# A change to a kernel

A Trainium2 kernel in Tile. Each change is traced through the code before it is run; then its result is given, and at the end why.

## The inputs

From the reference program:

~~~python
D_MODEL = 1024
BATCH = 1
SEQ = 512
DEPTH = 2
DA_HEADS = 4
DA_QK_DIM = 64
DA_V_DIM = 2 * DA_QK_DIM
RET_HEADS = 4
RET_QK_DIM = 64
RET_V_DIM = 64
RET_CHUNK = 128
SC_WIDTH = 256
SC_GROUPS = 4
CONV_W = 3
D_FF = 2816
REL_BUCKETS = 32
REL_MAX_DIST = 128
ROPE_THETA = 10000.0
Q_BLOCK = 128
EPS = 1e-6
N_BRANCH = 3
DA_QK_W = DA_HEADS * 2 * DA_QK_DIM
DA_V_W = DA_HEADS * DA_V_DIM
RET_QK_W = RET_HEADS * RET_QK_DIM
RET_V_W = RET_HEADS * RET_V_DIM
IN_SPLITS = (DA_QK_W, DA_QK_W, DA_V_W,
             RET_QK_W, RET_QK_W, RET_V_W, RET_V_W,
             SC_WIDTH, SC_WIDTH, SC_WIDTH,
             N_BRANCH * D_MODEL)
IN_WIDTH = 2 * DA_QK_W + DA_V_W + 2 * RET_QK_W + 2 * RET_V_W + 3 * SC_WIDTH + N_BRANCH * D_MODEL
kernel_name = "hybrid_gated_diffattn_retention_shortconv"
_drawn_inputs = setup_inputs
def setup_inputs(seed: int = 0) -> dict:
    key = jax.random.key(seed)
    ks = jax.random.split(key, 24)
    f32 = jnp.float32
    nrm = lambda k, shape, s: jax.random.normal(k, shape, f32) * s
    gain = lambda k, shape: 1.0 + 0.05 * jax.random.normal(k, shape, f32)
    return {
        "x": nrm(ks[0], (BATCH, SEQ, D_MODEL), 1.0),
        "rel_bias": nrm(ks[1], (REL_BUCKETS, DA_HEADS), 0.5),
        "norm_mix_g": gain(ks[2], (DEPTH, D_MODEL)),
        "w_in": nrm(ks[3], (DEPTH, D_MODEL, IN_WIDTH), D_MODEL ** -0.5),
        "b_gate": nrm(ks[4], (DEPTH, N_BRANCH * D_MODEL), 0.02),
        "da_q_norm_g": gain(ks[5], (DEPTH, DA_QK_DIM)),
        "da_k_norm_g": gain(ks[6], (DEPTH, DA_QK_DIM)),
        "da_lambda": nrm(ks[7], (DEPTH, 4, DA_QK_DIM), 0.1),
        "da_subln_g": gain(ks[8], (DEPTH, DA_V_DIM)),
        "ret_norm_g": gain(ks[9], (DEPTH, RET_V_DIM)),
        "sc_conv_w": nrm(ks[10], (DEPTH, CONV_W, SC_WIDTH), CONV_W ** -0.5),
        "sc_conv_b": nrm(ks[11], (DEPTH, SC_WIDTH), 0.02),
        "w_branch_da": nrm(ks[12], (DEPTH, DA_V_W, D_MODEL), DA_V_W ** -0.5),
        "w_branch_ret": nrm(ks[13], (DEPTH, RET_V_W, D_MODEL), RET_V_W ** -0.5),
        "w_branch_sc": nrm(ks[14], (DEPTH, SC_WIDTH, D_MODEL), SC_WIDTH ** -0.5),
        "w_out": nrm(ks[15], (DEPTH, D_MODEL, D_MODEL), 0.5 * D_MODEL ** -0.5),
        "norm_ffn_g": gain(ks[16], (DEPTH, D_MODEL)),
        "w_ffn_in": nrm(ks[17], (DEPTH, D_MODEL, 2 * D_FF), D_MODEL ** -0.5),
        "ffn_conv_w": nrm(ks[18], (DEPTH, CONV_W, D_FF), CONV_W ** -0.5),
        "ffn_conv_b": nrm(ks[19], (DEPTH, D_FF), 0.02),
        "w_ffn_out": nrm(ks[20], (DEPTH, D_FF, D_MODEL), 0.5 * D_FF ** -0.5),
    }
def setup_inputs(seed=0):
    import zlib
    import numpy as np
    out = dict(_drawn_inputs(seed))
    spreads = {}
    factors = {'b_gate': 8.0,
     'da_q_norm_g': 3.538,
     'da_k_norm_g': 3.935,
     'da_subln_g': 3.94,
     'ret_norm_g': 4.405,
     'sc_conv_b': 7.136,
     'ffn_conv_b': 7.273}
    for name, (base, spread) in spreads.items():
        noise = np.random.default_rng([zlib.crc32(name.encode()), seed]).standard_normal(out[name].shape)
        drawn = base * np.exp(spread * noise) if base else spread * noise
        out[name] = __import__('jax').numpy.asarray(drawn.astype(out[name].dtype))
    for name, factor in factors.items():
        out[name] = (out[name] * factor).astype(out[name].dtype)
    return out
~~~

## The kernel

This version passes the check below.

~~~python
import math
from contextlib import ExitStack
import numpy as np
import concourse.bass as bass
import concourse.tile as tile
from concourse import mybir
from concourse.masks import make_identity
from concourse._compat import with_exitstack
F32 = mybir.dt.float32
F32R = mybir.dt.float32r
I32 = mybir.dt.int32
AF = mybir.ActivationFunctionType
ALU = mybir.AluOpType
AX = mybir.AxisListType
PSUM = bass.MemoryType.PSUM
DRAM = bass.MemoryType.DRAM
P = 128
D = 1024
S = 512
DEPTH = 2
KT = D // P
ST = S // P
H = 4
DFF = 2816
FT = DFF // P
GROUPS = (5, 9, 8)
AHEAD = (2, 1, 1)
EARLY = (2, 5)
HALF = S // 2
BUCKETS = 32
MAX_DIST = 128
EPS = 1e-6
BIG = 1.0e30
NTU = 30
STATS = 2
WARM = 11
SINGLE = 1
FILL = 80
SOME = 5
COVER = 3.9
DONE = object()
HL = 3
NN = 9
G_MIX, G_FFN, B_GATE, G_Q, G_K, G_SUB, G_RET = 0, 8, 16, 40, 41, 42, 43
SC_W, SC_B, FF_W, FF_B, NPAR = 44, 50, 52, 118, 140
@with_exitstack
def trunk(ctx, tc, xT, wr, wh, wt, wda, wret, wsc, wo, wf, w2, par, lamp, relb, onehot, mask, rope, gtab, out):
    nc = tc.nc
    V, A, G, T = nc.vector, nc.scalar, nc.gpsimd, nc.tensor
    cp = ctx.enter_context(tc.tile_pool(name="cp", bufs=1))
    wp = ctx.enter_context(tc.tile_pool(name="wp", bufs=3))
    tp = ctx.enter_context(tc.tile_pool(name="tp", bufs=1))
    sp = ctx.enter_context(tc.tile_pool(name="sp", bufs=4))
    ctx.enter_context(tc.tile_pool(name="edge", bufs=1, side="right")).tile([P, 8], F32, name="edge")
    phase = [None]
    pm = ctx.enter_context(tc.tile_pool(name="pm", bufs=4, space=PSUM))
    pa = ctx.enter_context(tc.tile_pool(name="pa", bufs=4, space=PSUM))
    dr = ctx.enter_context(tc.tile_pool(name="dr", bufs=1, space=DRAM))
    def temp(name, w=S):
        return tp.tile([P, w], F32, tag="s", name=name, bufs=6, padded_shape=[P, S])
    def gslot(name):
        return phase[0].tile([P, S], F32, tag="g", name=name, bufs=9)
    def pairN(name):
        return tp.tile([P, 2, S], F32R, tag="N", name=name, bufs=NN)
    def pairA(name, w=S):
        return phase[0].tile([P, 2, w], F32R, tag="aT", name=name, bufs=2, padded_shape=[P, 2, S])
    def slotX(name):
        return tp.tile([P, 2, S], F32R, tag="x", name=name, bufs=KT)
    def wide(name, dt=F32R):
        return tp.tile([P, ST, 256], dt, tag="N", name=name, bufs=NN)
    def run(steps):
        for _ in steps:
            pass
    def weave(first, second):
        due = 0.0
        for _ in first:
            due += COVER
            while due > 0.0:
                cost = next(second, None)
                if cost is None:
                    break
                due -= cost
        run(second)
    def staggered(tasks):
        t = 0
        while tasks:
            live = []
            for start, task in tasks:
                if start <= t and next(task, DONE) is DONE:
                    continue
                live.append((start, task))
            tasks = live
            t += 1
            yield
    def small(n, name):
        return sp.tile([P, n], F32, tag=f"s{n}", name=name, bufs=8)
    def main(name):
        return pm.tile([P, S], F32, tag="main", name=name)
    def aux(name):
        return pa.tile([P, S], F32, tag="aux", name=name)
    starting = [True]
    def ordered(i):
        if starting[0]:
            tc.keep_in_program_order(i)
        return i
    def load_w(src, name):
        n = int(np.prod(src.shape[1:]))
        with tc.high_priority():
            raw = wp.tile([P, n], F32, tag="raw", bufs=4, name="raw_" + name, padded_shape=[P, D])
            ordered(nc.sync.dma_start(raw if len(src.shape) == 2 else raw.rearrange("p (b n) -> p b n", b=src.shape[1]), src))
        return raw
    def split_w(raw, name):
        n = int(np.prod(raw.shape[1:]))
        with tc.high_priority():
            tag, bufs = ("", HL) if 2 * n > D else ("b", 2)
            hi, lo = [
                wp.tile([P, n], F32R, tag=t + tag, name=f"{t}_{name}", padded_shape=[P, D if n > D // 2 else D // 2], bufs=bufs)
                for t in ("hi", "lo")
            ]
            flat = len(raw.shape) == 2
            h, w = [t if flat else t.rearrange("p (b n) -> p b n", b=raw.shape[1]) for t in (hi, lo)]
            A.copy(h, raw)
            V.tensor_tensor(w, raw, h.bitcast(F32), ALU.subtract)
        return hi, lo
    def weights(src, name):
        return split_w(load_w(src, name), name)
    def mm3(o, a, b, start, stop, more=False, queue=False):
        for i, (p, q) in enumerate(((0, 0), (0, 1), (1, 0))):
            t = T.matmul(o, a[p], b[q], start=start and i == 0, stop=stop and i == 2, skip_group_check=more)
            if queue:
                tc.keep_in_program_order(t)
    def split(src, hi, lo, g=None):
        if g is None:
            A.copy(hi, src)
            V.tensor_tensor(lo, src, hi.bitcast(F32), ALU.subtract)
        else:
            A.activation(hi, src, AF.Copy, scale=g)
            V.scalar_tensor_tensor(lo, src, g, hi.bitcast(F32), ALU.mult, ALU.subtract)
        return hi, lo
    def split2(src, t, g=None):
        n = src.shape[-1]
        return split(src, t[:, 0, :n], t[:, 1, :n], g)
    ident = cp.tile([P, P], F32, name="ident")
    ones = cp.tile([P, P], F32, name="ones")
    cp.tile([P, FILL], F32, name="fill")
    x = [cp.tile([P, S], F32, name=f"x{k}") for k in range(KT)]
    mask_t = cp.tile([P, P], F32, name="mask_t")
    make_identity(nc, ident)
    G.memset(ones, 1.0)
    warm = cp.tile([P, 32], F32, name="warm")
    A.activation(warm[:, 0:1], ones[:, 0:1], AF.Tanh)
    ps = pa.tile([P, S], F32, tag="aux", name="ps_warm")
    for _ in range(WARM):
        T.matmul(ps[:, :P], ones, ones, start=True, stop=True)
    pars = [cp.tile([P, NPAR], F32, name=f"par{l}") for l in range(DEPTH)]
    with tc.high_priority():
        ordered(nc.sync.dma_start(pars[0], par[0]))
    def load_x(k):
        with tc.high_priority():
            ordered(nc.sync.dma_start(x[k], xT[:, k]))
    gtab_t = cp.tile([P, ST, 8], F32, name="gtab_t")
    def constants():
        for l in range(1, DEPTH):
            nc.sync.dma_start(pars[l], par[l])
        nc.sync.dma_start(gtab_t, gtab)
        nc.sync.dma_start(mask_t, mask)
    line = dr.tile([H, 640], F32, name="line")
    def biases():
        rb = cp.tile([BUCKETS + 1, 16], F32, name="rb")[:, :H]
        V.memset(rb[BUCKETS : BUCKETS + 1], -BIG)
        G.dma_start(rb[:BUCKETS], relb)
        for a, b in ((0, 512), (512, 640)):
            oh = temp(f"oh{a}", b - a)[: BUCKETS + 1]
            G.dma_start(oh, onehot[:, a:b])
            ps = aux(f"psb{a}")
            T.matmul(ps[:H, : b - a], rb, oh, start=True, stop=True)
            row = temp(f"line{a}", b - a)[:H]
            V.tensor_copy(row, ps[:H, : b - a])
            G.dma_start(line[:, a:b], row)
    pads = [cp.tile([P, S + 2], F32, name=f"pad{i}") for i in range(2)]
    for t in pads:
        G.memset(t[:, 0:2], 0.0)
    def rsqrt(f, v, n, name):
        t = sp.tile([P, n], F32, tag=f"nt{n}", name=f"nt{name}", bufs=2)
        V.tensor_scalar(t.bitcast(I32), v.bitcast(I32), 1, None, ALU.logical_shift_right)
        V.tensor_scalar(f.bitcast(I32), t.bitcast(I32), -1.0, float(0x5F3759DF), ALU.mult, ALU.add)
        for _ in range(3):
            V.scalar_tensor_tensor(t, f, -0.5, f, ALU.mult, ALU.mult)
            V.tensor_tensor(t, t, v, ALU.mult)
            V.scalar_tensor_tensor(f, t, 1.5, f, ALU.add, ALU.mult)
    def split_x(l, which, name, k):
        return split2(x[k], slotX(f"xs{k}{name}"), pars[l][:, which + k : which + k + 1])
    def norm_x(name):
        *_, last = norm_steps(name)
        return last
    pinned, turned, late = [False], [None], ExitStack()
    def begin(i):
        if pinned[0]:
            tc.keep_in_program_order(i)
        return i
    def norm_steps(name):
        ss = temp(f"ss{name}")
        A.activation(ss, x[0], AF.Square)
        for k in range(1, KT):
            sq = temp(f"sq{k}{name}")
            A.activation(sq, x[k], AF.Square)
            V.tensor_tensor(ss, ss, sq, ALU.add)
        ps = aux(f"pss{name}")
        for st in range(ST):
            i = T.matmul(ps[:, st : st + 1], ss[:, st * P : (st + 1) * P], ones[:, 0:1], start=True, stop=True)
            if not st:
                begin(i)
        yield i
        ms = small(4, f"ms{name}")
        V.tensor_scalar(ms, ps[:, 0:4], 1.0 / D, EPS, ALU.mult, ALU.add)
        r = sp.tile([P, 4], F32, tag="r", name=f"r{name}", bufs=2)
        rsqrt(r, ms, 4, name)
        pr = transposes(lambda st: r[:, st : st + 1].broadcast_to([P, P]), f"pr{name}")
        rB = sp.tile([P, S], F32, tag="rB", name=f"rB{name}", bufs=1)
        A.copy(rB, pr)
        yield r, rB
    def project(xg, ps, w, at=None, between=None):
        for k, xk in enumerate(xg):
            if k == at:
                pinned[0] = True
                late.enter_context(tc.issue_after(between().ins))
                pinned[0] = False
            sl = slice(k * P, (k + 1) * P)
            mm3(ps, (w[0][:, sl], w[1][:, sl]), xk, k == 0, k == len(xg) - 1)
    def rms_cols(sq, n, scale, name):
        ms = small(n, f"ms{name}")
        V.tensor_reduce(ms, sq, AX.X, ALU.add)
        V.tensor_scalar(ms, ms, scale, EPS, ALU.mult, ALU.add)
        f = small(n, f"f{name}")
        rsqrt(f, ms, n, name)
        return f
    def transposes(src, name):
        ps = aux(name)
        for st in range(ST):
            i = T.transpose(ps[:, st * P : (st + 1) * P], src(st), ident)
            if not st:
                begin(i)
        turned[0] = i
        return ps
    def conv(dst, padt, wcol, bcol):
        A.activation(dst, padt[:, 2 : S + 2], AF.Identity, bias=bcol, scale=wcol(2))
        V.scalar_tensor_tensor(dst, padt[:, 1 : S + 1], wcol(1), dst, ALU.mult, ALU.add)
        V.scalar_tensor_tensor(dst, padt[:, 0:S], wcol(0), dst, ALU.mult, ALU.add)
    def layer(l):
        with tc.tile_pool(name=f"mix{l}", bufs=1, reuse_waits="tile", side="right") as mp:
            phase[0] = mp
            mix(l, mp)
        with tc.tile_pool(name=f"ffn{l}", bufs=1, reuse_waits="tile", side="right") as fp:
            ffn(l, fp)
    def mix(l, mp):
        pt = pars[l]
        L = f"L{l}"
        klz = mp.tile([P, 2, S], F32R, name=f"klz{L}")
        state = mp.tile([P, 2, ST - 1, P], F32R, name=f"state{L}")
        qz = [mp.tile([P, ST, 2, P], F32R, name=f"qz{a}{L}") for a in range(2)]
        rope_t = mp.tile([P, 2, ST, 64], F32, name=f"rope{L}")
        bias_t = mp.tile([P, H, S], F32, name=f"bias{L}")
        G.memset(state.bitcast(F32), 0.0)
        G.memset(klz.bitcast(F32), 0.0)
        for t in qz:
            G.memset(t.bitcast(F32), 0.0)
        def back(h, n):
            at = bias_t[:, h, n - 1 : n]
            return bass.AP(at.tensor, at.offset, [at.ap[0], (-1, n)])
        def tables():
            at = line[:, 0:1]
            G.dma_start(bias_t, bass.AP(at.tensor, at.offset, [[1, P], [640, H], [1, S]]))
        lam_init = 0.8 - 0.6 * math.exp(-0.3 * l)
        xg = []
        if l:
            xg = [split_x(l, G_MIX, f"m{L}", k) for k in range(KT)]
        def natural(src, w, name, evacuate):
            ps = [main(f"pn{name}{st}")[:, :w] for st in range(ST)]
            for u in range(4):
                for ks in (((2 * u,), (2 * u + 1,)) if u < SINGLE and len(xg) < KT else ((2 * u, 2 * u + 1),)):
                    new = range(len(xg), max(len(xg), KT if ks[-1] == 5 else ks[-1] + 1))
                    for k in new:
                        load_x(k)
                    cols = slice((ks[0] % 2) * w, (ks[-1] % 2 + 1) * w)
                    raw = load_w(src[u, :, cols], f"n{name}{ks[0]}")
                    with tc.high_priority():
                        for k in new:
                            xg.append(split_x(l, G_MIX, f"m{L}", k))
                    hi, lo = split_w(raw, f"n{name}{ks[0]}")
                    if len(xg) == KT:
                        starting[0] = False
                    for st in range(ST):
                        cols = slice(st * P, (st + 1) * P)
                        for j, k in enumerate(ks):
                            sl = slice(j * w, (j + 1) * w)
                            mm3(
                                ps[st],
                                (xg[k][0][:, cols], xg[k][1][:, cols]),
                                (hi[:, sl], lo[:, sl]),
                                k == 0,
                                k == KT - 1,
                            )
                        if ks[-1] == KT - 1:
                            evacuate(st, ps[st])
                yield w / 100.0
        rr = []
        g8 = lambda t: t.rearrange("p (g d) -> p g d", d=64)
        def evacuate_rqk(st, ps):
            pre = temp(f"pre{st}{L}")
            V.tensor_tensor(g8(pre), g8(ps), rret[:, st].unsqueeze(2).broadcast_to([P, 8, 64]), ALU.mult)
            t = gslot(f"rr{st}{L}")
            tb = temp(f"tb{st}{L}")
            cs = rope_t[:, 0, st].unsqueeze(1).broadcast_to([P, 8, 64])
            sn = rope_t[:, 1, st].unsqueeze(1).broadcast_to([P, 8, 64])
            V.tensor_tensor(g8(t), g8(pre), cs, ALU.mult)
            V.tensor_tensor(g8(tb)[:, :, 0:32], g8(pre)[:, :, 32:64], sn[:, :, 0:32], ALU.mult)
            V.tensor_tensor(g8(tb)[:, :, 32:64], g8(pre)[:, :, 0:32], sn[:, :, 32:64], ALU.mult)
            V.tensor_tensor(t, t, tb, ALU.add)
            rr.append(t)
        first = natural(wr[l, 0], S, f"rqk{L}", evacuate_rqk)
        for _ in range(STATS):
            next(first)
        if not l:
            for _ in range(3 - STATS):
                next(first)
            constants()
        nc.sync.dma_start(rope_t, rope)
        r, rB = norm_x(f"m{L}")
        r2 = small(4, f"r2{L}")
        V.tensor_tensor(r2, r, r, ALU.mult)
        V.tensor_scalar(r2, r2, 1.0 / 64, None, ALU.mult)
        rh = small(4, f"rh{L}")
        V.tensor_scalar(rh, r, 0.5, None, ALU.mult)
        rqk = sp.tile([P, ST, 2, 2], F32, tag="rqk", name=f"rqk{L}", bufs=2)
        rb_ = r.unsqueeze(2).broadcast_to([P, ST, 2])
        V.tensor_scalar(rqk[:, :, 0], rb_, -0.125, None, ALU.mult)
        V.tensor_scalar(rqk[:, :, 1], rb_, 1.0, None, ALU.mult)
        rret = sp.tile([P, ST, 8], F32, tag="rret", name=f"rret{L}", bufs=2)
        V.tensor_tensor(rret, gtab_t, r.unsqueeze(2).broadcast_to([P, ST, 8]), ALU.mult)
        run(first)
        if not l:
            biases()
        tables()
        lpt = temp(f"lam{L}", 256).rearrange("p (a d) -> p a d", d=64)
        G.dma_start(lpt, lamp[l].partition_broadcast(P))
        lp = temp(f"lp{L}", 128).rearrange("p (a d) -> p a d", a=2)
        V.tensor_tensor(lp, lpt[:, 0::2], lpt[:, 1::2], ALU.mult)
        ls = small(2, f"ls{L}")
        V.tensor_reduce(ls, lp, AX.X, ALU.add)
        A.activation(ls, ls, AF.Exp)
        nlam = sp.tile([P, 1], F32, tag="nlam", name=f"nlam{L}", bufs=2)
        V.tensor_tensor(nlam, ls[:, 1:2], ls[:, 0:1], ALU.subtract)
        V.tensor_scalar(nlam, nlam, -lam_init, None, ALU.add)
        rv = [pairN(f"rv{b}{L}").rearrange("p a (s e) -> p a s e", s=2) for b in range(2)]
        sg = wide(f"sg{L}", F32)
        def evacuate_rvg(st, ps):
            A.activation(sg[:, st], ps[:, 256:512], AF.Tanh, scale=rh[:, st : st + 1])
            split(ps[:, 0:256], rv[st // 2][:, 0, st % 2], rv[st // 2][:, 1, st % 2], r[:, st : st + 1])
            V.scalar_tensor_tensor(sg[:, st], sg[:, st], 1.0, ps[:, 256:512], ALU.add, ALU.mult)
        run(natural(wr[l, 1], S, f"rvg{L}", evacuate_rvg))
        qkv = [None] * H
        def head_chunk(h):
            nat = wide(f"nat{h}{L}", F32)
            v = pairN(f"v{h}{L}")
            ms = small(16, f"msqk{h}{L}")
            def evacuate(st, ps):
                sl = slice(st * P, (st + 1) * P)
                A.copy(nat[:, st], ps[:, 0:256])
                A.activation(ps[:, 0:256], ps[:, 0:256], AF.Square)
                split(ps[:, 256:384], v[:, 0, sl], v[:, 1, sl], r[:, st : st + 1])
                V.tensor_reduce(ms[:, 4 * st : 4 * st + 4], g8(ps[:, 0:256]), AX.X, ALU.add)
            qkv[h] = nat, v
            yield from natural(wh[l, h], 384, f"h{h}{L}", evacuate)
            m4 = ms.rearrange("p (s g) -> p s g", g=4)
            V.tensor_tensor(m4, m4, r2.unsqueeze(2).broadcast_to([P, ST, 4]), ALU.mult)
            V.tensor_scalar(ms, ms, EPS, None, ALU.add)
            f = small(16, f"fqk{h}{L}")
            rsqrt(f, ms, 16, f"qk{h}{L}")
            yield 0.5
            V.tensor_tensor(f, f, rqk.rearrange("p s a b -> p (s a b)"), ALU.mult)
            n4 = nat.rearrange("p s (g d) -> p (s g) d", d=64)
            V.tensor_tensor(n4, n4, f.unsqueeze(2).broadcast_to([P, 16, 64]), ALU.mult)
        om = [None] * KT
        def attention(h):
            while not ready[h]:
                next(rest)
            nat, v = qkv[h]
            halves = slice(0, 64), slice(64, P)
            gq, gk = pt[:, G_Q : G_Q + 1], pt[:, G_K : G_K + 1]
            qs2, kh2 = pairN(f"q{h}{L}"), pairN(f"k{h}{L}")
            ps = transposes(lambda st: nat[:, st, 0:P], f"pt0{h}{L}")
            for m in range(2):
                a, b = halves[m], halves[1 - m]
                A.activation(qs2[a, m], ps[a], AF.Copy, scale=gq[a])
                V.scalar_tensor_tensor(qs2[b, m], ps[a], gq[a], qs2[a, m].bitcast(F32), ALU.mult, ALU.subtract)
            ps = transposes(lambda st: nat[:, st, P : 2 * P], f"pt1{h}{L}")
            for m in range(2):
                a, b = halves[m], halves[1 - m]
                A.activation(kh2[a, m], ps[a], AF.Copy, scale=gk[a])
                A.activation(kh2[b, m], ps[a], AF.Copy, scale=gk[a])
                V.scalar_tensor_tensor(klz[a, m], ps[a], gk[a], kh2[a, m].bitcast(F32), ALU.mult, ALU.subtract)
            yield
            yield
            o = mp.tile([P, S], F32, tag="o", name=f"o{h}{L}", bufs=2)
            zs = sp.tile([P, 4], F32, tag="zs", name=f"zs{h}{L}", bufs=2)
            ms = sp.tile([P, 4], F32, tag="mso", name=f"mso{h}{L}", bufs=2)
            st_ = [{} for _ in range(ST)]
            def scores(i):
                W = (i + 1) * P
                nm = f"{h}{i}{L}"
                qs = slice(i * P, (i + 1) * P)
                z = small(2, f"z{nm}")
                e = []
                pS2 = [aux(f"pS{m}{nm}") for m in range(2)]
                for m in range(2):
                    T.matmul(pS2[m][:, :W], qs2[:, m, qs], kh2[:, m, :W], start=True, stop=False)
                    T.matmul(pS2[m][:, :W], qs2[:, m, qs], klz[:, m, :W], start=False, stop=True)
                for m, pS in enumerate(pS2):
                    s_ = temp(f"s{m}{nm}", W)
                    mn = small(1, f"mn{m}{nm}")
                    V.tensor_tensor_reduce(s_, pS[:, :W], back(h, W), 1.0, 3.0e38, ALU.add, ALU.min, mn)
                    A.activation(s_, s_, AF.Exp, bias=mn, scale=-1.0, accum_out=z[:, m : m + 1])
                    e.append(s_)
                st_[i].update(z=z, e=e)
            def combine(i):
                z, e = st_[i]["z"], st_[i]["e"]
                c = small(2, f"c{h}{i}{L}")
                V.reciprocal(c, z)
                V.tensor_copy(zs[:, i : i + 1], c[:, 0:1])
                V.scalar_tensor_tensor(c[:, 1:2], c[:, 1:2], nlam, z[:, 0:1], ALU.mult, ALU.mult)
                V.scalar_tensor_tensor(e[0], e[1], c[:, 1:2], e[0], ALU.mult, ALU.add)
            def turn(i):
                W = (i + 1) * P
                e = st_[i]["e"]
                pT = aux(f"pT{h}{i}{L}")
                for J in range(i + 1):
                    T.transpose(pT[:, J * P : (J + 1) * P], e[0][:, J * P : (J + 1) * P], ident)
                st_[i]["a"] = split2(pT[:, :W], pairA(f"aT{h}{i}{L}"))
            def values(i):
                if i % 2 == 0:
                    st_[0]["po"] = aux(f"po{i}{h}{L}").rearrange("p (i a e) -> p i a e", i=2, a=2)
                oi = st_[0]["po"][:, i % 2]
                ah, al = st_[i]["a"]
                qs = slice(i * P, (i + 1) * P)
                for J in range(i + 1):
                    js = slice(J * P, (J + 1) * P)
                    T.matmul(oi, ah[:, js], v[:, :, js], start=J == 0, stop=False)
                    T.matmul(oi[:, 0], al[:, js], v[:, 0, js], start=False, stop=J == i)
                A.copy(o[:, qs], oi[:, 0])
                V.tensor_tensor(o[:, qs], o[:, qs], oi[:, 1], ALU.add)
                A.activation(oi[:, 0], o[:, qs], AF.Square, scale=zs[:, i : i + 1], accum_out=ms[:, i : i + 1])
            for t in range(ST + 1):
                if t < ST:
                    scores(t)
                if t:
                    turn(t - 1)
                yield
                if t < ST:
                    combine(t)
                if t:
                    values(t - 1)
                yield
            V.tensor_scalar(ms, ms, 1.0 / P, EPS, ALU.mult, ALU.add)
            f = small(4, f"fo{h}{L}")
            rsqrt(f, ms, 4, f"o{h}{L}")
            V.scalar_tensor_tensor(f, f, 1.0 - lam_init, zs, ALU.mult, ALU.mult)
            V.tensor_tensor(
                o.rearrange("p (g d) -> p g d", d=P),
                o.rearrange("p (g d) -> p g d", d=P),
                f.unsqueeze(2).broadcast_to([P, 4, P]),
                ALU.mult,
            )
            yield
            yield
            ps = transposes(lambda st: o[:, st * P : (st + 1) * P], f"pto{h}{L}")
            om[h] = split2(ps, pairN(f"om{h}{L}"), pt[:, G_SUB : G_SUB + 1])
            yield
        kn = (wide(f"knh{L}"), wide(f"knl{L}"))
        def retention(p):
            if p == 0:
                for st in range(ST):
                    split(rr[st][:, 256:512], kn[0][:, st], kn[1][:, st])
            rT = []
            for c in (p, 2 + p):
                ps = transposes(lambda st: rr[st][:, c * P : (c + 1) * P], f"ptr{c}{L}")
                rT.append(split2(ps, pairN(f"rT{c}{L}")))
            rq, rk = rT
            for hh in range(2):
                b = slice(hh * 64, (hh + 1) * 64)
                A.copy(qz[0][b, :, hh], rq[0][b].bitcast(F32).rearrange("p (n i) -> p n i", n=ST))
                V.tensor_copy(qz[1][b, :, hh], rq[1][b].bitcast(F32).rearrange("p (n i) -> p n i", n=ST))
            yield
            yield
            es = slice(p * P, (p + 1) * P)
            pR = [aux(f"pR{b}{p}{L}").rearrange("p (n a e) -> p n a e", n=2, a=2) for b in range(2)]
            R = temp(f"R{p}{L}", 3 * P)
            R3 = R.rearrange("p (n e) -> p n e", e=P)
            for m in range(ST - 1):
                Rm, v2 = pR[m // 2][:, m % 2], rv[m // 2][:, :, m % 2, es]
                T.matmul(Rm, kn[0][:, m, es], v2, start=True, stop=False)
                T.matmul(Rm[:, 0], kn[1][:, m, es], v2[:, 0], start=False, stop=True)
            for b, ms in enumerate((slice(0, 2), slice(2, 3))):
                A.copy(R3[:, ms], pR[b][:, : ms.stop - ms.start, 0])
                V.tensor_tensor(R3[:, ms], R3[:, ms], pR[b][:, : ms.stop - ms.start, 1], ALU.add)
            V.tensor_tensor(R[:, P : 2 * P], R[:, P : 2 * P], R[:, 0:P], ALU.add)
            V.tensor_tensor(R[:, 2 * P : 3 * P], R[:, 2 * P : 3 * P], R[:, P : 2 * P], ALU.add)
            for hh in range(2):
                b = slice(hh * 64, (hh + 1) * 64)
                split(R3[b, :, b], state[b, 0, :, b], state[b, 1, :, b])
            o = temp(f"onr{p}{L}")
            ov = o.rearrange("p (n h d) -> p n h d", n=ST, h=2)
            PT = [None, None]
            def scores(b):
                pS = aux(f"pS{p}{b}{L}")
                for n in (2 * b, 2 * b + 1):
                    ns = slice(n * P, (n + 1) * P)
                    mm3(pS[:, n % 2 * 256 : n % 2 * 256 + 256], (rk[0][:, ns], rk[1][:, ns]), (qz[0][:, n], qz[1][:, n]), True, True)
                d_ = temp(f"rd{p}{b}{L}")
                V.tensor_tensor(
                    d_.rearrange("p (n i) -> p n i", n=ST),
                    pS.rearrange("p (n i) -> p n i", n=ST),
                    mask_t.unsqueeze(1).broadcast_to([P, ST, P]),
                    ALU.mult,
                )
                PT[b] = split2(d_, pairA(f"PT{p}{b}{L}"))
            def values(b):
                po = aux(f"por{p}{b}{L}").rearrange("p (n h a e) -> p n h a e", n=2, h=2, a=2)
                for n in (2 * b, 2 * b + 1):
                    ns = slice(n * P, (n + 1) * P)
                    on = po[:, n % 2]
                    for hh in range(2):
                        hs = slice((2 * p + hh) * 64, (2 * p + hh + 1) * 64)
                        cols = slice((n % 2 * 2 + hh) * P, (n % 2 * 2 + hh + 1) * P)
                        T.matmul(on[:, hh], PT[b][0][:, cols], rv[b][:, :, n % 2, hs], start=hh == 0, stop=False)
                        T.matmul(on[:, hh, 0], PT[b][1][:, cols], rv[b][:, 0, n % 2, hs], start=False, stop=n == 0 and hh == 1)
                    if n:
                        mm3(on[:, :, 0], (rq[0][:, ns], rq[1][:, ns]), (state[:, 0, n - 1], state[:, 1, n - 1]), False, True)
                oh = ov[:, 2 * b : 2 * b + 2]
                A.copy(oh, po[:, :, :, 0])
                V.tensor_tensor(oh, oh, po[:, :, :, 1], ALU.add)
            scores(0)
            yield
            scores(1)
            yield
            values(0)
            yield
            values(1)
            o8 = o.rearrange("p (g d) -> p g d", d=64)
            sq = temp(f"sqr{p}{L}")
            sqv = sq.rearrange("p (g d) -> p g d", d=64)
            A.activation(sqv, o8, AF.Square)
            f = rms_cols(sqv, 8, 1.0 / 64, f"r{p}{L}")
            yield
            fv = f.rearrange("p (n a) -> p n a", a=2)
            V.tensor_tensor(fv, fv, rh.unsqueeze(2).broadcast_to([P, ST, 2]), ALU.mult)
            V.tensor_tensor(o8, o8, f.unsqueeze(2).broadcast_to([P, 8, 64]), ALU.mult)
            onv = o.rearrange("p (n e) -> p n e", n=ST)
            V.tensor_tensor(onv, onv, sg[:, :, es], ALU.mult)
            yield
            yield
            ps = transposes(lambda st: o[:, st * P : (st + 1) * P], f"ptor{p}{L}")
            om[4 + p] = split2(ps, mp.tile([P, 2, S], F32R, name=f"omr{p}{L}"), pt[:, G_RET : G_RET + 1])
            yield
        def proj_T(u, name):
            w = weights(wt[l, u], f"t{L}{u}")
            ps = main(f"pt{name}")
            project(xg, ps, w)
            return ps
        def shortconv(j):
            ev = []
            for b in (1, 2, 0):
                if ev:
                    yield 5.2
                e = gslot(f"sc{b}{j}{L}")
                V.tensor_tensor(e, proj_T(2 * b + j, f"sc{b}{j}{L}"), rB, ALU.mult)
                ev.append(e)
            padt = pads[j]
            V.tensor_tensor(padt[:, 2 : S + 2], ev[0], ev[1], ALU.mult)
            y = gslot(f"scy{j}{L}")
            wc = SC_W + 3 * j
            conv(y, padt, lambda t: pt[:, wc + t : wc + t + 1], pt[:, SC_B + j : SC_B + j + 1])
            V.tensor_tensor(y, y, ev[2], ALU.mult)
            om[6 + j] = split2(y, pairN(f"oms{j}{L}"))
            yield 5.2
        bh = sp.tile([P, 24], F32, tag="bh", name=f"bh{L}", bufs=1)
        V.tensor_scalar(bh, pt[:, B_GATE : B_GATE + 24], 0.5, None, ALU.mult)
        def gate(b, d):
            j = b * KT + d
            t = gslot(f"gt{j}{L}")
            V.tensor_tensor(t, proj_T(6 + j, f"g{j}{L}"), rB, ALU.mult)
            A.activation(t, t, AF.Tanh, bias=bh[:, j : j + 1], scale=0.5)
            return t
        def branch(t, d, b, w, ks, mats):
            ps = main(f"pb{d}{b}{L}")
            for n, k in enumerate(ks):
                sl = slice(k * P, (k + 1) * P)
                mm3(ps, (w[0][:, sl], w[1][:, sl]), mats[n], n == 0, n == len(ks) - 1)
            V.scalar_tensor_tensor(t, t, 1.0, ps, ALU.add, ALU.mult)
        acc = [None] * KT
        def side(b, src, mats):
            for d in range(KT):
                t = gate(b, d)
                yield 5.2
                if d % 2 == 0:
                    w = weights(src[l, d // 2], f"b{b}{L}{d}")
                branch(t, d, b, w, range(2 * (d % 2), 2 * (d % 2) + 2), mats())
                if acc[d] is None:
                    acc[d] = t
                else:
                    V.tensor_tensor(acc[d], acc[d], t, ALU.add)
                yield 1.3
        ready = [False] * H
        def filler():
            side2 = side(2, wsc, lambda: om[6:8])
            def some(n):
                for _ in range(n):
                    yield next(side2)
            between = (shortconv(0), shortconv(1), some(SOME))
            for h in range(H):
                yield from head_chunk(h)
                ready[h] = True
                if h < H - 1:
                    yield from between[h]
            yield from side2
            yield from side(1, wret, lambda: om[4:6])
        rest = filler()
        weave(staggered([(4 * p, retention(p)) for p in range(2)] + [(6 + 8 * h, attention(h)) for h in range(H)]), rest)
        y = []
        for d in range(KT):
            t = gate(0, d)
            branch(t, d, 0, weights(wda[l, d], f"bd{L}{d}"), range(4), om[0:4])
            V.tensor_tensor(t, acc[d], t, ALU.add)
            y.append(split2(t, pairN(f"y{d}{L}")))
        for e in range(KT):
            w = weights(wo[l, e], f"o{L}{e}")
            ps = main(f"po{e}{L}")
            project(y, ps, w)
            V.scalar_tensor_tensor(x[e], ps, 0.5, x[e], ALU.mult, ALU.add)
    def ffn(l, fp):
        pt = pars[l]
        L = f"L{l}"
        xg = [split_x(l, G_FFN, f"f{L}", k) for k in range(KT)]
        steps = norm_steps(f"f{L}")
        norm = []
        def rooted():
            with tc.high_priority():
                norm.append(next(steps)[1])
            return turned[0]
        def summed():
            with tc.high_priority():
                return next(steps)
        X = [fp.tile([P, 2, 7, HALF], F32R, name=f"X{k}{L}") for k in range(KT // 2)]
        def sums4(name):
            return fp.tile([P, 4, HALF], F32, tag="sum", name=name, bufs=2)
        def halves(k):
            n = []
            for j in (k, k + KT // 2):
                t = temp(f"xn{j}{L}")
                V.scalar_tensor_tensor(t, x[j], pt[:, G_FFN + j : G_FFN + j + 1], norm[0], ALU.mult, ALU.mult)
                n.append(t)
            b11, b12, b21, b22 = n[0][:, :HALF], n[0][:, HALF:], n[1][:, :HALF], n[1][:, HALF:]
            t = sums4(f"xt{k}{L}")
            V.tensor_tensor(t[:, 0], b11, b12, ALU.subtract)
            V.scalar_tensor_tensor(t[:, 1], t[:, 0], -1.0, b22, ALU.mult, ALU.subtract)
            V.tensor_tensor(t[:, 2], b22, b12, ALU.subtract)
            V.scalar_tensor_tensor(t[:, 3], t[:, 1], -1.0, b21, ALU.mult, ALU.subtract)
            flat = lambda a: a.rearrange("p a s -> p (a s)")
            split(b11, X[k][:, 0, 0], X[k][:, 1, 0])
            split(n[1], flat(X[k][:, 0, 1:3]), flat(X[k][:, 1, 1:3]))
            split(flat(t), flat(X[k][:, 0, 3:7]), flat(X[k][:, 1, 3:7]))
        def plain(f):
            both = wf[l, f].rearrange("p (b n) -> p b n", n=S)
            ps = main(f"pg{f}{L}")
            project(xg, ps, split_w(load_w(both[:, 1::2], f"fg{L}{f}"), f"fg{L}{f}"), *(() if f else (6, summed)))
            pu = main(f"pu{f}{L}")
            wu = split_w(load_w(both[:, 0::2], f"fu{L}{f}"), f"fu{L}{f}")
            if not f:
                project(xg, pu, wu, 5, rooted)
            padt = pads[f % 2]
            V.tensor_tensor(padt[:, 2 : S + 2], ps, norm[0], ALU.mult)
            c = temp(f"c{f}{L}")
            wc = FF_W + 3 * f
            conv(c, padt, lambda t: pt[:, wc + t : wc + t + 1], pt[:, FF_B + f : FF_B + f + 1])
            A.activation(c, c, AF.Silu)
            if f:
                project(xg, pu, wu)
            u = temp(f"u{f}{L}")
            V.tensor_tensor(u, pu, norm[0], ALU.mult)
            V.tensor_tensor(u, u, c, ALU.mult)
            return split2(u, pairN(f"act{f}{L}"))
        def sums(f):
            upper, lower = [load_w(wf[l, f, :, b * D : (b + 1) * D], f"f{b}{L}{f}") for b in range(2)]
            a21, a11, a22, a12 = upper[:, :S], upper[:, S:], lower[:, :S], lower[:, S:]
            with tc.high_priority():
                w11 = split_w(a11, f"fa{L}{f}")
                s31 = fp.tile([P, 2, S], F32, tag="sum", name=f"s31{f}{L}", bufs=2)
                V.tensor_tensor(s31[:, 0], a21, a11, ALU.add)
                V.tensor_tensor(s31[:, 1], a21, a22, ALU.add)
                h31, l31 = slotX(f"h31{f}{L}"), slotX(f"l31{f}{L}")
                split(s31, h31, l31)
                s24 = fp.tile([P, 2, S], F32, tag="sum", name=f"s24{f}{L}", bufs=2)
                V.tensor_tensor(s24[:, 0], s31[:, 1], a11, ALU.add)
                V.tensor_tensor(s24[:, 1], s24[:, 0], a12, ALU.add)
                h24, l24 = slotX(f"h24{f}{L}"), slotX(f"l24{f}{L}")
                split(s24, h24, l24)
            return lower, w11, h31, l31, h24, l24
        def seven(f, lower, w11, h31, l31, h24, l24):
            w2212 = split_w(lower, f"fb{L}{f}")
            w22, w12 = [tuple(t[:, b * S : (b + 1) * S] for t in w2212) for b in range(2)]
            def product(o, w, b, start, stop):
                for k in range(KT // 2):
                    sl = slice(k * P, (k + 1) * P)
                    mm3(o, (w[0][:, sl], w[1][:, sl]), (X[k][:, 0, b], X[k][:, 1, b]), start and k == 0, stop and k == KT // 2 - 1, True)
            a = main(f"pa{f}{L}")[:, :HALF]
            b = main(f"pb{f}{L}")
            padt = pads[f % 2]
            u = temp(f"u{f}{L}")
            product(a, w11, 0, True, True)
            A.copy(padt[:, 2 : HALF + 2], a)
            product(b[:, HALF:], (h31[:, 1], l31[:, 1]), 3, True, True)
            A.copy(u[:, HALF:], b[:, HALF:])
            product(a, (h24[:, 0], l24[:, 0]), 4, False, True)
            A.copy(padt[:, HALF + 2 : S + 2], a)
            product(b[:, HALF:], (h24[:, 1], l24[:, 1]), 2, False, True)
            product(a, (h31[:, 0], l31[:, 0]), 5, False, True)
            V.tensor_tensor(u[:, HALF:], u[:, HALF:], a, ALU.add)
            product(b[:, :HALF], w12, 1, False, True)
            V.tensor_tensor(padt[:, 2 : S + 2], padt[:, 2 : S + 2], b, ALU.add)
            product(a, w22, 6, False, True)
            A.copy(u[:, :HALF], a)
            c = temp(f"c{f}{L}")
            wc = FF_W + 3 * f
            conv(c, padt, lambda t: pt[:, wc + t : wc + t + 1], pt[:, FF_B + f : FF_B + f + 1])
            A.activation(c, c, AF.Silu)
            V.tensor_tensor(u, u, c, ALU.mult)
            return split2(u, pairN(f"act{f}{L}"))
        def rows(grp, f0, act, d):
            ps = aux(f"p2{grp}{d}{L}")
            width = len(act)
            edge = min(width, KT // 2) if width > KT else 0
            for a, b in ((0, edge), (edge, width)):
                if a < b:
                    w = weights(w2[l, d, :, (f0 + a) * P : (f0 + b) * P], f"w2{L}{grp}{d}{a}")
                    for n in range(a, b):
                        if n == width - 1:
                            yield
                        sl = slice((n - a) * P, (n - a + 1) * P)
                        mm3(ps, (w[0][:, sl], w[1][:, sl]), act[n], n == 0, n == width - 1, queue=True)
            V.scalar_tensor_tensor(x[d], ps, -1.0 if grp else 1.0, x[d], ALU.mult, ALU.add)
            if l == DEPTH - 1 and grp == len(GROUPS) - 1:
                nc.sync.dma_start(out[:, d], x[d])
        f0 = 0
        todo = list(range(KT // 2))
        made = {}
        for grp, width in enumerate(GROUPS):
            act = []
            for f in range(f0, f0 + width):
                if grp:
                    for n in (f, f + 1):
                        if n < f0 + width and n not in made:
                            made[n] = sums(n)
                    act.append(seven(f, *made[f]))
                else:
                    act.append(plain(f))
                if f == 1:
                    late.close()
                if grp == 0 and f and todo:
                    halves(todo.pop(0))
            begun = [rows(grp, f0, act, d) for d in range(KT)]
            for d in range(AHEAD[grp]):
                next(begun[d])
            for d in range(KT):
                run(begun[d])
                if d in EARLY and grp + 1 < len(GROUPS):
                    n = f0 + width + EARLY.index(d)
                    made[n] = sums(n)
            f0 += width
    for l in range(DEPTH):
        layer(l)
def _consts():
    f = np.float32
    onehot = np.zeros((BUCKETS + 1, 640), f)
    half = BUCKETS // 2
    for n in range(640):
        dist = n - 127
        if dist < 0:
            onehot[BUCKETS, n] = -1.0
            continue
        b = dist
        if dist >= half:
            b = half + int(math.log(dist / half) / math.log(MAX_DIST / half) * (BUCKETS - half))
            b = min(b, BUCKETS - 1)
        onehot[b, n] = -1.0
    inv = (f(10000.0) ** (-np.arange(32, dtype=f) / f(32))).astype(f)
    ang = (np.arange(S, dtype=f)[:, None] * inv[None, :]).astype(f).astype(np.float64)
    cs, sn = np.cos(ang), np.sin(ang)
    table = np.stack([np.concatenate([cs, cs], 1), np.concatenate([-sn, sn], 1)], 0).astype(f)
    rope = np.ascontiguousarray(table.reshape(2, ST, P, 64).transpose(2, 0, 1, 3))
    mask = (np.arange(P)[None, :] >= np.arange(P)[:, None]).astype(f)
    pos = np.arange(S, dtype=np.float64)
    gtab = np.zeros((P, ST, 4, 2), f)
    for c in range(4):
        for b in range(2):
            g = np.float64(np.log1p(-(2.0 ** (-5.0 - (2 * (c % 2) + b)))))
            col = np.exp(g * pos) if c < 2 else np.exp(-g * pos) / 8.0
            gtab[:, :, c, b] = col.reshape(ST, P).T
    return onehot, mask, rope, gtab.reshape(P, ST, 8)
def _layout(i):
    C = np.ascontiguousarray
    def cols(w, n):
        L, kk, _ = w.shape
        return C(w.reshape(L, kk // P, P, n, P).transpose(0, 3, 2, 1, 4)).reshape(L, n, P, kk)
    w_in = i["w_in"]
    nat = np.concatenate([w_in[:, :, o + h * P : o + (h + 1) * P] for h in range(H) for o in (0, 512, 1024)], 2)
    def rows(w, n, width):
        return C(w.reshape(DEPTH, 4, 2, P, n, width).transpose(0, 4, 1, 3, 2, 5)).reshape(DEPTH, n, 4, P, 2 * width)
    def two(w):
        return C(cols(w, KT).reshape(DEPTH, 4, 2, P, 256).transpose(0, 1, 3, 2, 4)).reshape(DEPTH, 4, P, 512)
    a = {}
    a["xT"] = C(i["x"][0].T.reshape(KT, P, S).transpose(1, 0, 2))
    a["wr"] = rows(w_in[:, :, 1536:2560], 2, S)
    a["wh"] = rows(nat, H, 384)
    a["wt"] = cols(w_in[:, :, 2560:], NTU)
    a["wda"] = cols(i["w_branch_da"], KT)
    a["wret"] = two(i["w_branch_ret"])
    a["wsc"] = two(i["w_branch_sc"])
    a["wo"] = cols(i["w_out"], KT)
    wf = i["w_ffn_in"].reshape(DEPTH, 2, KT // 2, P, 2, FT, P)[:, :, :, :, ::-1].transpose(0, 5, 3, 1, 4, 2, 6)
    a["wf"] = C(wf).reshape(DEPTH, FT, P, 2 * KT * P)
    a["w2"] = cols(i["w_ffn_out"], KT)
    par = np.zeros((DEPTH, P, NPAR), np.float32)
    par[:, :, G_MIX : G_MIX + 8] = i["norm_mix_g"].reshape(DEPTH, KT, P).transpose(0, 2, 1)
    par[:, :, G_FFN : G_FFN + 8] = i["norm_ffn_g"].reshape(DEPTH, KT, P).transpose(0, 2, 1)
    par[:, :, B_GATE : B_GATE + 24] = i["b_gate"].reshape(DEPTH, 24, P).transpose(0, 2, 1)
    par[:, :, G_Q] = np.concatenate([i["da_q_norm_g"]] * 2, 1)
    par[:, :, G_K] = np.concatenate([i["da_k_norm_g"]] * 2, 1)
    par[:, :, G_SUB] = i["da_subln_g"]
    par[:, :, G_RET] = np.concatenate([i["ret_norm_g"]] * 2, 1)
    par[:, :, SC_W : SC_W + 6] = i["sc_conv_w"].reshape(DEPTH, 3, 2, P).transpose(0, 3, 2, 1).reshape(DEPTH, P, 6)
    par[:, :, SC_B : SC_B + 2] = i["sc_conv_b"].reshape(DEPTH, 2, P).transpose(0, 2, 1)
    par[:, :, FF_W : FF_W + 66] = i["ffn_conv_w"].reshape(DEPTH, 3, FT, P).transpose(0, 3, 2, 1).reshape(DEPTH, P, 66)
    par[:, :, FF_B : FF_B + 22] = i["ffn_conv_b"].reshape(DEPTH, FT, P).transpose(0, 2, 1)
    a["par"] = par
    a["lamp"] = C(i["da_lambda"])
    a["relb"] = C(i["rel_bias"])
    a["onehot"], a["mask"], a["rope"], a["gtab"] = _consts()
    return a
_ORDER = ["xT", "wr", "wh", "wt", "wda", "wret", "wsc", "wo", "wf", "w2", "par", "lamp", "relb", "onehot", "mask", "rope", "gtab"]
def kernel(**inputs):
    import concourse.bacc as _bacc
    from concourse.bass_utils import run_bass_kernel_spmd as _run
    arrays = _layout({k: np.asarray(v) for k, v in inputs.items()})
    nc = _bacc.Bacc("TRN2", target_bir_lowering=False, num_devices=1, dynamic_dma_scratch_size=4096)
    maps, args = {}, []
    for name in _ORDER:
        a = arrays[name]
        maps[f"in_{name}"] = a
        args.append(nc.dram_tensor(f"in_{name}", a.shape, mybir.dt.from_np(a.dtype), kind="ExternalInput").ap())
    args.append(nc.dram_tensor("out_0", (P, KT, S), F32, kind="ExternalOutput").ap())
    with tile.TileContext(nc, schedule_with_timeline_sim=True) as tc:
        trunk(tc, *args)
    r = _run(nc, [maps], core_ids=[0])
    got = r.results[0]["out_0"]
    return np.ascontiguousarray(got.transpose(1, 0, 2).reshape(D, S).T)[None]
~~~

## The check

Each version is built for the chip and then run in the instruction-level simulator with its race detector on. The run must end, and the outputs must be finite and agree with the reference within bounds. A version can fail by a data race, a semaphore race, a deadlock, NaN or inf, wrong values, a read of memory that it has not written, or a refusal by the build. The simulator fills memory that was never written with NaN and refuses most reads of bytes that still belong to an earlier tile. Tile gives a tile its slot at its first write; tiles of one tag take their slots in the order in which the code first writes them, while other ready work may be reordered; a deadlock over slots is found when the kernel is built.

## Change 1, to the kernel above

~~~diff
--- before.py
+++ after.py
@@ -23,9 +23,8 @@
 H = 4
 DFF = 2816
 FT = DFF // P
-GROUPS = (5, 9, 8)
-AHEAD = (2, 1, 1)
-EARLY = (2, 5)
+GROUPS = (5, 4, 4, 4, 5)
+SOLID = 4
 HALF = S // 2
 BUCKETS = 32
 MAX_DIST = 128
@@ -704,13 +703,14 @@
                 h24, l24 = slotX(f"h24{f}{L}"), slotX(f"l24{f}{L}")
                 split(s24, h24, l24)
             return lower, w11, h31, l31, h24, l24
-        def seven(f, lower, w11, h31, l31, h24, l24):
+        def seven(f, other, lower, w11, h31, l31, h24, l24):
             w2212 = split_w(lower, f"fb{L}{f}")
             w22, w12 = [tuple(t[:, b * S : (b + 1) * S] for t in w2212) for b in range(2)]
             def product(o, w, b, start, stop):
                 for k in range(KT // 2):
                     sl = slice(k * P, (k + 1) * P)
-                    mm3(o, (w[0][:, sl], w[1][:, sl]), (X[k][:, 0, b], X[k][:, 1, b]), start and k == 0, stop and k == KT // 2 - 1, True)
+                    mm3(o, (w[0][:, sl], w[1][:, sl]), (X[k][:, 0, b], X[k][:, 1, b]), start and k == 0, stop and k == KT // 2 - 1, True, True)
+                    next(other, None)
             a = main(f"pa{f}{L}")[:, :HALF]
             b = main(f"pb{f}{L}")
             padt = pads[f % 2]
@@ -734,47 +734,56 @@
             A.activation(c, c, AF.Silu)
             V.tensor_tensor(u, u, c, ALU.mult)
             return split2(u, pairN(f"act{f}{L}"))
-        def rows(grp, f0, act, d):
-            ps = aux(f"p2{grp}{d}{L}")
+        def rows(grp, f0, act, ds):
             width = len(act)
-            edge = min(width, KT // 2) if width > KT else 0
-            for a, b in ((0, edge), (edge, width)):
-                if a < b:
-                    w = weights(w2[l, d, :, (f0 + a) * P : (f0 + b) * P], f"w2{L}{grp}{d}{a}")
-                    for n in range(a, b):
-                        if n == width - 1:
-                            yield
-                        sl = slice((n - a) * P, (n - a + 1) * P)
-                        mm3(ps, (w[0][:, sl], w[1][:, sl]), act[n], n == 0, n == width - 1, queue=True)
-            V.scalar_tensor_tensor(x[d], ps, -1.0 if grp else 1.0, x[d], ALU.mult, ALU.add)
-            if l == DEPTH - 1 and grp == len(GROUPS) - 1:
-                nc.sync.dma_start(out[:, d], x[d])
+            per = KT // width
+            for d0 in range(ds.start, ds.stop, per):
+                cols = slice(f0 * P, (f0 + width) * P)
+                if per > 1:
+                    raw = load_w(w2[l, d0 : d0 + per, :, cols].rearrange("d p n -> p d n"), f"w2{L}{grp}{d0}")
+                else:
+                    raw = load_w(w2[l, d0, :, cols], f"w2{L}{grp}{d0}")
+                w = split_w(raw, f"w2{L}{grp}{d0}")
+                for d in range(d0, d0 + per):
+                    ps = aux(f"p2{grp}{d}{L}")
+                    for n in range(width):
+                        sl = slice(((d - d0) * width + n) * P, ((d - d0) * width + n + 1) * P)
+                        for i, (p, q) in enumerate(((0, 0), (0, 1), (1, 0))):
+                            t = T.matmul(ps, w[p][:, sl], act[n][q], start=n == i == 0, stop=n == width - 1 and i == 2)
+                            tc.keep_in_program_order(t)
+                            if n < width - 1 or i < 2:
+                                yield
+                    V.scalar_tensor_tensor(x[d], ps, -1.0 if grp else 1.0, x[d], ALU.mult, ALU.add)
+                    if l == DEPTH - 1 and grp == len(GROUPS) - 1:
+                        nc.sync.dma_start(out[:, d], x[d])
+                    yield
         f0 = 0
         todo = list(range(KT // 2))
         made = {}
+        other = iter(())
         for grp, width in enumerate(GROUPS):
             act = []
             for f in range(f0, f0 + width):
                 if grp:
                     for n in (f, f + 1):
-                        if n < f0 + width and n not in made:
+                        if n < FT and n not in made:
                             made[n] = sums(n)
-                    act.append(seven(f, *made[f]))
+                    act.append(seven(f, other, *made[f]))
                 else:
                     act.append(plain(f))
                 if f == 1:
                     late.close()
                 if grp == 0 and f and todo:
                     halves(todo.pop(0))
-            begun = [rows(grp, f0, act, d) for d in range(KT)]
-            for d in range(AHEAD[grp]):
-                next(begun[d])
-            for d in range(KT):
-                run(begun[d])
-                if d in EARLY and grp + 1 < len(GROUPS):
-                    n = f0 + width + EARLY.index(d)
+            run(other)
+            if not grp:
+                for half in (range(SOLID // 2), range(SOLID // 2, SOLID)):
+                    run(rows(grp, f0, act, half))
+                    n = f0 + width + half.start // (SOLID // 2)
                     made[n] = sums(n)
+            other = rows(grp, f0, act, range(0 if grp else SOLID, KT))
             f0 += width
+        run(other)
     for l in range(DEPTH):
         layer(l)
 def _consts():
~~~

### Trace

1. The diff, hunk by hunk.
 - Constants: `GROUPS = (5, 4, 4, 4, 5)` and `SOLID = 4` replace three constants. The sum is 5+4+4+4+5 = 22 = FT.
 - `seven` takes the generator `other`. Its matmuls get `queue=True`, and each of 7×4 = 28 (product, k) steps calls `next(other, None)`.
 - `rows` walks a range `ds`, loads `per = KT // width` output blocks in one weight tile, and yields after each single matmul. It touches tags `raw`, `hi`, `lo`, `aux`, and `x[d]`.
 - The main loop prepares sums across group borders (`n < FT`), runs d = 0..3 of group 0 at once, and defers all other rows but group 4's into the next group's `seven` calls. It touches tags `N`, `x`, `hib`/`lob`, `raw`, `sum`.

2. Names and indices. `AHEAD` and `EARLY` had uses only in the replaced loop, so no stale name remains. `half` does not shadow `halves` or `HALF`. For width 5, `per` = 1, and for width 4, `per` = 2. Group 0 covers `range(0,2)`, `range(2,4)`, then `range(4,8)`; the others cover 0,2,4,6 in pairs. Each d is met once per group.

3. Late binding of generators. `rows(grp, f0, act, ...)` receives its values as arguments; the body starts later, but `act = []` in the loop rebinds the outer name and leaves the old list to the generator. When created, `act` is already full, so `len(act)` is 5 or 4. The delay is harmless.

4. The new weight load. `w2[l, d0 : d0 + per, :, cols]` has shape [2, 128, 512]; the rearrange gives [128, 2, 512]. `load_w` computes n = 1024, makes `raw` [P, 1024], and writes it through `"p (b n) -> p b n"` with b = 2, so block d sits at columns (d−d0)·512. It returns the flat tile, which `split_w` treats as flat with n = 1024. The slice `((d - d0) * width + n) * P` for d−d0 = 1, n = 3 is 896..1024, the last block. For width 5 the tile is [P, 640] and its last slice is 512..640. The SBUF side keeps partitions in dim 0, as the Trainium skill's DMA rules demand, and the partition swap is on the DRAM side.

5. Accumulation flags in `rows`. `start=n == i == 0` is true only for n = 0, i = 0. `stop` is true at n = width−1, i = 2. The order hi·hi, hi·lo, lo·hi matches `mm3`. Could interleaved product matmuls clear its bits? The Trainium skill's PSUM page says a `first_mm` clears only the bank of its output over the quadrants written; `ps` is an `aux` tile, `a` and `b` are `main` tiles, and live tiles occupy different banks. `b[:, :HALF]` with `start=False` still overwrites, because the start into `b[:, HALF:]` cleared that whole bank. Nothing inserted between touches it.

6. Yields. The last matmul of a d skips its yield, then `scalar_tensor_tensor` adds to `x[d]`, then one yield. Steps per d are 12 (width 4) or 15 (width 5). Group 0's remainder is 4×15 = 60 steps against 4×28 = 112 offered; groups 1 to 3 have 96 against 112, 112 and 140. Anything left is emitted by `run(other)`, and the final `run(other)` emits group 4, where the output DMAs are.

7. Is `x` changed before something needs its old value? `halves` reads `x[j]`; it pops one at f = 1, 2, 3, 4, so all four finish in code before the first `rows`. `xg` is split at the start of `ffn`. Later groups only read and rewrite `x[d]` in turn. The sign `-1.0 if grp else 1.0` still separates `plain` acts from `seven` acts, since only group 0 uses `plain`.

8. Tag `N`, 9 slots. Group 1 holds at most the five acts of group 0 plus its own four: 9. At the first act of group 2, all reads of group 0's acts are emitted, leaving 4. Groups 2 and 3 hold at most 8. Group 4 holds at most group 3's four plus five: 9, with group 2's reads already emitted by the end of group 3's loop. The nine slots suffice, and no act waits on a read placed later in the pinned order.

9. Tag `x`, 8 slots. Each `sums` takes four. Before `seven(f)` only f and f+1 exist. `sums(7)` at f = 6 needs the four of 5, whose products are all emitted already. `sums(5)` needs the `xg` slots, and `plain(4)` precedes it. At a border, f = 8 makes `sums(9)`, again just two sets. At f = 21, n = 22 fails `n < FT`.

10. Tags `hib`/`lob`, 2 slots: `w11` of f and f+1. Rows weights have n = 1024 or 640, so `2 * n > D` sends them to `hi`/`lo` and they do not intrude.

11. Tags `hi`/`lo`, 3 slots, the place where pinned PE order could close a cycle. Writes in code order: W(f) = `w2212`, then row chunks. A chunk lasts 24 or 15 steps; when a new one starts, the former chunk's reads are all emitted. So at any write at most W(f) or one chunk is still to be read later in code, leaving a slot. Even with 15-step chunks, c0, W(f), cA, cB: cB takes the slot freed by c0. No write needs a later pinned matmul.

12. Tag `raw`, 4 slots. At `sums(f+1)` live tiles are lower(f), upper(f+1), lower(f+1): three. `seven(f)` splits lower(f) first, then a chunk load finds lower(f+1) and itself. After group 0's second half: lower 5, upper 6, lower 6. Room remains, and first writes follow code order.

13. PSUM and `sum`. `main` needs two per `seven`, `aux` one per d, four slots each; `sum` remains two per set, consumed inside `sums`. No tile shapes or bufs grew, so SBUF space does not move.

14. Ordering across engines. `A.copy(padt..., a)` reads `a` between products; Tile tracks that access and the following accumulating matmul. The new pins only fix PE program order, and the added steps write no byte that a `seven` reads.

15. Weighing. Nothing traced yields a wrong index, stale tile or cycle. The riskiest new access is group 4's ninth `N` tile; group 3's 96 steps are all emitted within the 112 that group 4's first four `seven` calls offer, so no row still reads group 3's acts when it is written. The remaining doubt is how the builder treats many more pinned matmuls, which the Trainium skill does not say. A pass is the forecast.

Verdict before the run: it passes the check (chance of passing: 87 in 100).

### Result

The version passed the check. It also gave the right result on a Trainium2 chip.

## Why change 1 passed

A near version deadlocked:

~~~text
DeadlockException: Deadlock detected!
Tile hi_w2L010_5161 (needed by I-5163, InstTensorCopy from kernel.py::121) is waiting for a slot of tag 'hib' of pool 'wp' (bufs=2); all of that tag's slots are held by hi_faL010_5131, hi_faL09_5003.
Tile raw_f1L011_5308 (needed by I-5309, InstDMACopy from kernel.py::109) is waiting for a slot of tag 'raw' of pool 'wp' (bufs=4); all of that tag's slots are held by raw_f0L011_5306, raw_w2L010_5159, raw_w2L011_5218, raw_w2L012_5276.
If the tiles on a line above must be live at the same time, raise bufs= for their tag or give some of them another tag.
  line 869, in kernel: with tile.TileContext(nc, schedule_with_timeline_sim=True) as tc:
~~~

From that version to this one:

~~~diff
--- before.py
+++ after.py
@@ -737,5 +737,5 @@
         def rows(grp, f0, act, ds):
             width = len(act)
-            per = max(1, KT // width // 2) if width * 2 <= KT else 1
+            per = KT // width
             for d0 in range(ds.start, ds.stop, per):
                 cols = slice(f0 * P, (f0 + width) * P)
~~~

The risk lay in the tags `hib`/`lob`, which have two slots. `sums` keeps both for `w11` of f and f+1. `split_w` chooses by `("", HL) if 2 * n > D else ("b", 2)`.

With `per = KT // width`, a width-4 chunk has n = 2·512 = 1024, so 2·n = 2048 > 1024 and it takes `hi`/`lo`. Width 5 gives n = 640, and 1280 > 1024 also takes them.

In the near version `max(1, KT // width // 2)` is 1 for width 4, so n = 512. Since 1024 > 1024 is false, the chunk needs `hib`. The message shows `hi_w2L010` (layer 0, group 1, d0 = 0) waiting for `hib`, held by `hi_faL010` and `hi_faL09`.

That chunk is first asked for by `next(other, None)` after the k = 0 `mm3` of `product(a, w11, 0, True, True)` in `seven(9)`. Its first matmul is pinned ahead of the k = 1 `mm3`, which still reads `hi_faL09`. The slot therefore waits on a matmul queued behind the one needing it.

The blocked `raw` tag likely follows: three of its four holders are `raw_w2` tiles, the first being the chunk whose split cannot start. The deciding rule is in the code; the message confirms it.

The trace in hindsight. The forecast was right. Step 10 decided it: row weights of n = 1024 or 640 satisfy `2 * n > D` and stay out of `hib`/`lob`, both of whose slots belong to `w11` of f and f+1. The near version's holders match that count. Step 11 closed the companion tags `hi`/`lo` under the pinned order. The 60 and 96 generator steps against 112, 112 and 140 offered and the eight `x` tiles recount correctly; the nine `N` tiles are only an upper bound. One clause of step 2 is false: group 4 has width 5, so its `per` is 1 and it covers d = 0..7 singly, not in pairs; each d is still met once, so the forecast is unaffected. Step 15's doubt about many more pinned matmuls is settled for this build. It ranked the ninth `N` tile as riskiest, while the near version broke at `hib`. No step rested on left-out lines.

To carry over. When weight chunks of a new width are interleaved with pinned matmuls, compute each chunk's n through the tag choice in `split_w`, and check that the chosen tag has a slot not held for a matmul pinned later.
